# A change to a kernel

A Trainium2 kernel in Tile. Each change is traced through the code before it is run; then its result is given, and at the end why.

## The inputs

From the reference program:

~~~python
D_MODEL = 1024
BATCH = 1
SEQ = 256
DEPTH = 1
D_MIX = D_MODEL
D_A = D_MIX // 2
D_B = D_MIX - D_A
HEAD_CH = 64
N_HEADS_A = D_A // HEAD_CH
N_HEADS_B = D_B // HEAD_CH
CONV_A_WIDTH = 3
CONV_B_WIDTH = 31
D_IN = 3 * D_A + 2 * D_B
N_GROUPS = 4
EXPERTS_PER_GROUP = 8
N_EXPERTS = N_GROUPS * EXPERTS_PER_GROUP
TOP_K_IN_GROUP = 2
D_EXPERT = D_MODEL // 2
EPS = 1e-6
kernel_name = "hybrid_shortconv_conformer_hmoe_encoder"
_drawn_inputs = setup_inputs
def setup_inputs(seed: int = 0) -> dict:
    key = jax.random.key(seed)
    ks = jax.random.split(key, 20)
    f32 = jnp.float32
    nrm = lambda k, shape, scale: jax.random.normal(k, shape, f32) * scale
    L = DEPTH
    return {
        "x": jax.random.normal(ks[0], (BATCH, SEQ, D_MODEL), f32),
        "norm_mix_g": 1.0 + nrm(ks[1], (L, D_MODEL), 0.02),
        "w_in": nrm(ks[2], (L, D_MODEL, D_IN), D_MODEL ** -0.5),
        "conv_a_w": nrm(ks[3], (L, CONV_A_WIDTH, D_A), CONV_A_WIDTH ** -0.5),
        "conv_b_w": nrm(ks[4], (L, CONV_B_WIDTH, D_B), CONV_B_WIDTH ** -0.5),
        "conv_b_bias": nrm(ks[5], (L, D_B), 0.02),
        "ln_b_g": 1.0 + nrm(ks[6], (L, D_B), 0.02),
        "ln_b_b": nrm(ks[7], (L, D_B), 0.02),
        "beta_a": 1.0 + nrm(ks[8], (L, D_A), 0.02),
        "beta_b": 1.0 + nrm(ks[9], (L, D_B), 0.02),
        "w_out": nrm(ks[10], (L, D_MIX, D_MODEL), D_MIX ** -0.5),
        "norm_ffn_g": 1.0 + nrm(ks[11], (L, D_MODEL), 0.02),
        "w_route_group": nrm(ks[12], (L, D_MODEL, N_GROUPS), D_MODEL ** -0.5),
        "b_route_group": nrm(ks[13], (L, N_GROUPS), 0.01),
        "w_route_expert": nrm(ks[14], (L, D_MODEL, N_EXPERTS), D_MODEL ** -0.5),
        "b_route_expert": nrm(ks[15], (L, N_EXPERTS), 0.01),
        "w1": nrm(ks[16], (L, N_EXPERTS, D_MODEL, D_EXPERT), D_MODEL ** -0.5),
        "w3": nrm(ks[17], (L, N_EXPERTS, D_MODEL, D_EXPERT), D_MODEL ** -0.5),
        "w2": nrm(ks[18], (L, N_EXPERTS, D_EXPERT, D_MODEL), D_EXPERT ** -0.5),
        "norm_final_g": 1.0 + nrm(ks[19], (D_MODEL,), 0.02),
    }
def setup_inputs(seed=0):
    import zlib
    import numpy as np
    out = dict(_drawn_inputs(seed))
    spreads = {}
    factors = {'ln_b_g': 3.265,
     'ln_b_b': 3.61,
     'beta_a': 3.465,
     'beta_b': 3.23,
     'norm_ffn_g': 2.863,
     'b_route_group': 8.0,
     'b_route_expert': 4.232,
     'norm_final_g': 2.838}
    for name, (base, spread) in spreads.items():
        noise = np.random.default_rng([zlib.crc32(name.encode()), seed]).standard_normal(out[name].shape)
        drawn = base * np.exp(spread * noise) if base else spread * noise
        out[name] = __import__('jax').numpy.asarray(drawn.astype(out[name].dtype))
    for name, factor in factors.items():
        out[name] = (out[name] * factor).astype(out[name].dtype)
    return out
~~~

## The kernel

This version passes the check below. Parts that the changes do not touch are left out, as marked.

~~~python
from contextlib import ExitStack
import concourse.bass as bass
import concourse.tile as tile
from concourse import mybir
from concourse.bass import ds
from concourse.masks import make_identity
from concourse._compat import with_exitstack
FT = mybir.dt.float32
FR = mybir.dt.float32r
BF = mybir.dt.bfloat16
I32 = mybir.dt.int32
U32 = mybir.dt.uint32
AF = mybir.ActivationFunctionType
OP = mybir.AluOpType
AX = mybir.AxisListType
PSUM = bass.MemoryType.PSUM
P = 128
T = 256
D = 1024
KD = D // P
CM = 512
NB = CM // P
E_ALL = 32
GRP = 4
EPG = E_ALL // GRP
F = 512
KF = F // P
CAP = 64
EPS = 1e-6
NEG = -1e30
BIG = 1024.0
RING = 20
WA, WB = 3, 31
HALO = (WB - 1) // 2
@with_exitstack
def encoder_kernel(ctx, tc, x, norm_mix_g, w_in, conv_a_w, conv_b_w, conv_b_bias, ln_b_g, ln_b_b,
                   beta_a, beta_b, w_out, norm_ffn_g, w_route_group, b_route_group,
                   w_route_expert, b_route_expert, w1, w3, w2, norm_final_g, out):
    nc = tc.nc
    PE, V, S, G = nc.tensor, nc.vector, nc.scalar, nc.gpsimd
    ring = ctx.enter_context(tc.tile_pool(name="ring", bufs=1))
    cst = ctx.enter_context(tc.tile_pool(name="cst", bufs=1))
    pacc = ctx.enter_context(tc.tile_pool(name="pacc", bufs=1, space=PSUM))
    ps = ctx.enter_context(tc.tile_pool(name="ps", bufs=2, space=PSUM))
    mixctx = ExitStack()
    mx = mixctx.enter_context(tc.tile_pool(name="mx", bufs=1))
    mx2 = mixctx.enter_context(tc.tile_pool(name="mx2", bufs=2))
    ctx.enter_context(tc.manual_schedule())
    stream = []
    w_in_v = w_in[0].rearrange("(p k) c -> p k c", k=KD)
    COL = {"i": 0, "b": 1, "c": 2, "v": 3, "g": 4}
    for h in range(2):
        for name in "gv":
            c0 = COL[name] * CM + 256 * h
            stream.append((("in", name, h), w_in_v[:, :, c0:c0 + 256]))
    for name in "cib":
        c0 = COL[name] * CM
        for h in range(2):
            stream.append((("in", name, h), w_in_v[:, 4 * h:4 * h + 4, c0:c0 + CM]))
    w_out_v = w_out[0].rearrange("(b p) d -> p b d", p=P)
    for j in range(4):
        stream.append((("out", j), w_out_v[:, 2 * j:2 * j + 2, :]))
    w1_v = w1[0].rearrange("e (p k) f -> e p k f", k=KD)
    w3_v = w3[0].rearrange("e (p k) f -> e p k f", k=KD)
    w2_v = w2[0].rearrange("e (p k) d -> e p k d", k=KF)
    for pr in range(E_ALL // 2):
        for nm, wv, hk in (("w1", w1_v, 4), ("w3", w3_v, 4), ("w2", w2_v, 2)):
            for h in range(2):
                for e in (2 * pr, 2 * pr + 1):
                    if nm == "w2" and e >= E_ALL - 2:
                        stream.append(((nm, e, h), wv[e][:, :, 512 * h:512 * (h + 1) - 256 * h]))
                    else:
                        stream.append(((nm, e, h), wv[e][:, hk * h:hk * (h + 1), :]))
    for e in (E_ALL - 2, E_ALL - 1):
        stream.append((("w2", e, 2), w2_v[e][:, :, 768:]))
    tiles, owner = {}, {}
    free = [(0, n) for n in range(RING)]
    order, halves = [1000], {}
    nxt = [0]
    def slot(key, dt=FT, name="wt"):
        free.sort()
        owner[key] = free.pop(0)[1]
        return ring.tile([P, 2048], dt, name=name, tag=f"w{owner[key]}")
    def done(*keys, rank=None):
        for key in keys:
            order[0] += 1
            free.append((rank or order[0], owner.pop(key)))
    def both(*keys):
        return [(w, key) for key in keys for w in ("hi", "lo")]
    def fill(upto=None, spare=0):
        while nxt[0] < (len(stream) if upto is None else upto):
            key, src = stream[nxt[0]]
            if key[2:] == (2,):
                tv = halves[key[1]][:, 1]
            elif len(free) <= spare:
                break
            elif src.shape[2] == 256 and key[0] == "w2":
                halves[key[1]] = slot(key).rearrange("p (h a b) -> p h a b", h=2, a=KF)
                tv = halves[key[1]][:, 0]
            else:
                tv = slot(key).rearrange("p (a b) -> p a b", a=src.shape[1])
            nc.sync.dma_start(out=tv, in_=src)
            tiles[key] = tv
            nxt[0] += 1
    NPR = WB + WA + 5
    R_B, R_A, R_BIAS, R_LG, R_LB, R_BA, R_BB = 0, WB, WB + WA, WB + WA + 1, WB + WA + 2, WB + WA + 3, WB + WA + 4
    prow = mx.tile([NPR, CM], FT, name="prow", tag="prow")
    g1 = cst.tile([P, KD], FT, name="g1")
    S.dma_start(out=g1, in_=norm_mix_g.rearrange("o (p k) -> (o p) k", k=KD))
    S.dma_start(out=prow[0:WB], in_=conv_b_w[0])
    S.dma_start(out=prow[R_A:R_A + WA], in_=conv_a_w[0])
    S.dma_start(out=prow[R_BA:R_BA + 1], in_=beta_a)
    S.dma_start(out=prow[R_BB:R_BB + 1], in_=beta_b)
    x1 = cst.tile([P, 2, D], FT, name="x1")
    xv = x[0].rearrange("(h p) d -> p h d", p=P)
# ... lines 116 to 121 left out
    epst = cst.tile([P, 1], FT, name="epst")
    V.memset(epst, EPS)
    warm = cst.tile([P, 1], FT, name="warm")
    S.activation(warm, epst, AF.Sqrt)
    ident = cst.tile([P, P], FT, name="ident")
    make_identity(nc, ident)
    NR = 8 + E_ALL
    g2 = cst.tile([P, KD], FT, name="g2")
    g2r = mx.tile([KD, P], FT, name="g2r")
    wr = cst.tile([P, KD, NR], FT, name="wr")
    brow = cst.tile([1, NR], FT, name="brow")
# ... lines 133 to 136 left out
    gf8 = cst.tile([KD, P], FT, name="gf8")
# ... lines 138 to 144 left out
    onesd = cst.tile([P, P], FT, name="onesd")
    V.memset(onesd, 1.0 / CM)
    hsel = cst.tile([P, 2], FT, name="hsel")
# ... lines 148 to 150 left out
    onerow = cst.tile([1, P], FT, name="onerow")
    V.memset(onerow, 1.0)
    ones_bf = cst.tile([P, P], BF, name="ones_bf")
    V.memset(ones_bf, 1.0)
    tri = cst.tile([P, P], BF, name="tri")
    G.memset(tri, 1.0)
    G.affine_select(out=tri, in_=tri, compare_op=OP.is_gt, fill=0.0, base=0,
                    pattern=[[1, P]], channel_multiplier=-1)
    iota = cst.tile([P, CAP], FT, name="iota")
    G.iota(iota, pattern=[[1, CAP]], base=0, channel_multiplier=0, allow_small_or_imprecise_dtypes=True)
    ioe = cst.tile([P, E_ALL], FT, name="ioe")
    G.iota(ioe, pattern=[[1, E_ALL]], base=0, channel_multiplier=0, allow_small_or_imprecise_dtypes=True)
    gid = cst.tile([P, GRP, EPG], FT, name="gid")
    G.iota(gid, pattern=[[1, GRP], [0, EPG]], base=0, channel_multiplier=0,
           allow_small_or_imprecise_dtypes=True)
    def acc_tiles():
        return [[pacc.tile([P, 512], FT, name=f"acc{a}{b}", tag=f"acc{a}{b}") for b in range(2)]
                for a in range(2)]
    def tmp(n=T):
        return mx2.tile([P, T + 2], FT, name="tmp", bufs=8)[:, 0:n]
    hT = mx.tile([P, KD, T], FT, name="hT", tag="hT")
    ss = cst.tile([P, 2], FT, name="ss")
    r1 = cst.tile([P, 2], FT, name="r1")
    pt = [t for row in acc_tiles() for t in row]
    prb = ps.tile([P, T], FT, name="prb", tag="mm")
    for _ in range(14):
        PE.transpose(prb[:, 0:P], ident, ident)
    rb = tmp()
    for h in range(2):
        jk = mx.tile([P, D], FT, name="jk0", tag="ub")
        V.scalar_tensor_tensor(jk, x1[:, h], 1.0, x1[:, h], op0=OP.mult, op1=OP.mult, accum_out=ss[:, h:h + 1])
        xk = x1[:, h].rearrange("p (d k) -> p k d", k=KD)
        for k in range(KD):
            PE.transpose(pt[k // 2][:, (k % 2) * T + h * P:(k % 2) * T + h * P + P], xk[:, k], ident)
    S.activation(r1, ss, AF.Sqrt, bias=epst, scale=1.0 / D)
    V.reciprocal(r1, r1)
    for h in range(2):
        PE.transpose(prb[:, h * P:(h + 1) * P], r1[:, h:h + 1].to_broadcast([P, P]), ident)
    S.copy(rb, prb)
    for k in range(KD):
        V.scalar_tensor_tensor(hT[:, k], pt[k // 2][:, (k % 2) * T:(k % 2) * T + T], g1[:, k:k + 1], rb,
                               op0=OP.mult, op1=OP.mult)
    ub = mx.tile([P, NB, T + 2 * HALO], FT, name="ub", tag="ub")
    G.memset(ub[:, :, 0:HALO], 0.0)
    G.memset(ub[:, :, T + HALO:], 0.0)
    xhi = slot("xhi", FR, "xhi").rearrange("p (k t) -> p k t", k=KD)
    xlo = slot("xlo", FR, "xlo").rearrange("p (k t) -> p k t", k=KD)
    hi, lo = {}, {}
    def split_hi(key):
        w = tiles[key]
        h_ = slot(("hi", key), FR, "whi").rearrange("p (a b) -> p a b", a=w.shape[1])
        S.copy(h_, w)
        hi[key] = h_
    def split_lo(key, rank, eng=G):
        w = tiles.pop(key)
        l_ = slot(("lo", key), FR, "wlo").rearrange("p (a b) -> p a b", a=w.shape[1])
        eng.tensor_tensor(l_, w, hi[key].bitcast(FT), op=OP.subtract)
        lo[key] = l_
        done(key, rank=rank)
    NPJ = [0]
    def proj(name, b, between=None):
        NPJ[0] += 1
        p = ps.tile([P, T], FT, name="pj", tag=("h", "mm")[NPJ[0] % 2])
        if name in "gv":
            n = [("in", name, b // 2)] * KD
            sl = [(k, slice(b % 2 * P, (b % 2 + 1) * P)) for k in range(KD)]
        else:
            n = [("in", name, k // 4) for k in range(KD)]
            sl = [(k % 4, slice(b * P, (b + 1) * P)) for k in range(KD)]
        if n[0] not in hi:
            for k in range(KD):
                PE.matmul(p, tiles[n[k]][:, sl[k][0], sl[k][1]], hT[:, k], start=(k == 0), stop=(k == KD - 1))
            return p
        for k in range(KD):
            w = hi[n[k]][:, sl[k][0], sl[k][1]]
            PE.matmul(p, w, xhi[:, k], start=(k == 0), stop=False)
            PE.matmul(p, w, xlo[:, k], start=False, stop=False)
        if between:
            between()
        for k in range(KD):
            PE.matmul(p, lo[n[k]][:, sl[k][0], sl[k][1]], xhi[:, k], start=False, stop=(k == KD - 1))
        return p
    y = mx.tile([P, 2 * NB, T], FT, name="y")
    vb = y[:, NB:, :]
    cacc = [pacc.tile([P, 512], FT, name=f"ca{b}", tag=f"acc0{b}") for b in range(2)]
    ready = [False] * NB
    prm = cst.tile([P, NB, NPR], FT, name="prm")
    def conv_one(b):
        a = cacc[b % 2][:, (b // 2) * T:(b // 2) * T + T]
        w = lambda j: prm[:, b, R_B + j:R_B + j + 1]
        V.tensor_scalar(a, ub[:, b, 0:T], w(0), prm[:, b, R_BIAS:R_BIAS + 1], op0=OP.mult, op1=OP.add)
        yield
        for j in range(1, WB):
            V.scalar_tensor_tensor(vb[:, b] if j == WB - 1 else a, ub[:, b, j:j + T], w(j), a,
                                   op0=OP.mult, op1=OP.add)
            yield
# ... lines 247 to 259 left out
    taps = conv_b()
    def run_taps(n):
        for _ in range(n):
            if next(taps, False) is False:
                return
    def sig(p):
        sg = tmp()
        S.activation(sg, p, AF.Sigmoid)
        return sg
    def val(b, sg):
        p = proj("v", b)
        V.tensor_tensor(ub[:, b, HALO:HALO + T], p, sg, op=OP.mult)
        ready[b] = True
    G_, V_, C_, I_, B_ = [[("in", n, h) for h in range(2)] for n in "gvcib"]
    pgt = proj("g", 0)
    S.copy(xhi, hT)
    V.tensor_tensor(xlo, hT, xhi.bitcast(FT), op=OP.subtract)
    sg = sig(pgt)
    pp = ps.tile([P, NB, NPR], FT, name="pp", tag="mm")
# ... lines 279 to 290 left out
    done(G_[0], V_[0], rank=24)
# ... lines 292 to 302 left out
    S.activation(warm, epst, AF.Sqrt)
    done(*both(G_[1], V_[1]), rank=35)
    split_lo(I_[0], 41)
    split_hi(I_[1])
    split_lo(I_[1], 46)
    split_hi(B_[0])
    split_lo(B_[0], 50)
    fill(spare=3)
    ca = mx.tile([P, NB, T], FT, name="ca", tag="hT")
    uas = {}
    def a_in(b):
        ai = tmp()
        S.copy(ai, proj("i", b))
        ua = tmp(T + 2)
        G.memset(ua[:, 0:1], 0.0)
        G.memset(ua[:, T + 1:], 0.0)
        G.tensor_tensor(ua[:, 1:T + 1], ai, ca[:, b], op=OP.mult)
        uas[b] = ua
    def a_conv(b):
        ua = uas.pop(b)
        for j in range(WA):
            t = y[:, b] if j == 0 else tmp()
            S.mul(t, ua[:, j:j + T], prm[:, b, R_A + j:R_A + j + 1])
            if j:
                G.tensor_tensor(y[:, b], y[:, b], t, op=OP.add)
    def a_out(b, between=None):
        V.tensor_tensor(y[:, b], proj("b", b, between), y[:, b], op=OP.mult)
    hst, sqh = {}, {}
    def head_stat(g0, b, first):
        if first:
            if b == 0:
                hst[g0] = ps.tile([P, NB, 2, 2], FT, name="hs", tag="mm")
            sqh[b] = tmp()
            S.activation(sqh[b], y[:, g0 + b], AF.Square)
            return
        for n in (b, b + 1):
            for h in range(2):
                PE.matmul(hst[g0][:, n, h], sqh[n][:, h * P:(h + 1) * P], hsel, start=True, stop=True)
    def head_factor(g0, b0, n, copy):
        rs = mx2.tile([P, NB, 2, 2], FT, name="rs")
        S.activation(rs[:, 0:n], hst[g0][:, b0:b0 + n], AF.Sqrt, bias=epst)
        V.reciprocal(rs[:, 0:n], rs[:, 0:n])
        out_ = []
        for b in range(n):
            rx = tmp().rearrange("p (h a c) -> p h a c", h=2, a=2)
            copy[b](rx, rs[:, b, :, :, None].to_broadcast([P, 2, 2, 64]))
            out_.append(rx)
        return out_
    def head_bcast(*rxs):
        p = ps.tile([P, 2, T], FT, name="hb", tag="h")
        for i, rx in enumerate(rxs):
            for h in range(2):
                PE.transpose(p[:, i, h * P:(h + 1) * P], rx[:, h].rearrange("p a b -> p (a b)"), ident)
        return [p[:, i] for i in range(len(rxs))]
# ... lines 357 to 376 left out
    def a_head(b, n):
        for i, r in enumerate(head_factor(0, b, n, [S.copy] * n)):
            ascale[b + i] = r
    def a_scale(b0):
        for b, p in zip((b0, b0 + 1), head_bcast(ascale[b0], ascale[b0 + 1])):
            t = tmp()
            S.mul(t, p, prm[:, b, R_BA:R_BA + 1])
            G.tensor_tensor(y[:, b], y[:, b], t, op=OP.mult)
    acc1 = [pacc.tile([P, 512], FT, name=f"acc1{b}", tag=f"acc1{b}") for b in range(2)]
    accs = [None, acc1]
    def oproj_a(blk, h, nh):
        w = tiles["out", blk // 2][:, blk % 2, nh * 512:(nh + 1) * 512]
        PE.matmul(accs[h][nh], y[:, blk, h * P:(h + 1) * P], w, start=(blk == 0), stop=False)
    a_out(0)
    run_taps(5)
    a_out(1)
    head_stat(0, 0, True)
    a_conv(3)
    run_taps(5)
    head_stat(0, 1, True)
    a_out(2, lambda: head_stat(0, 0, False))
    run_taps(1)
    a_head(0, 2)
    run_taps(8)
    a_out(3, lambda: a_scale(0))
    split_lo(("out", 2), 71)
    done(*both(*B_), "xhi", "xlo", rank=66)
    yhl = slot("yhl", FR, "yhl").rearrange("p (a b t) -> p a b t", a=2, b=NB)
    yhi, ylo = yhl[:, 0], yhl[:, 1]
    head_stat(0, 2, True)
    oproj_a(0, 1, 0)
    oproj_a(0, 1, 1)
    head_stat(0, 3, True)
    run_taps(4)
    head_stat(0, 2, False)
    a_head(2, 2)
    oproj_a(1, 1, 0)
    oproj_a(1, 1, 1)
    a_scale(2)
    split_lo(("out", 3), 78)
    run_taps(200)
    mu = ps.tile([P, T], FT, name="mu", tag="mm")
    for b in range(NB):
        PE.matmul(mu, onesd, vb[:, b], start=(b == 0), stop=(b == NB - 1))
    fill()
    accs[0] = [pacc.tile([P, 512], FT, name=f"acc0{b}", tag=f"acc0{b}") for b in range(2)]
    rest = [(2, 1, 0), (2, 1, 1), (3, 1, 0), (3, 1, 1)] + [(blk, 0, nh) for blk in range(NB) for nh in range(2)]
    def more(n):
        for _ in range(n):
            if rest:
                oproj_a(*rest.pop(0))
    va = [ps.tile([P, 1], FT, name="va", tag=("mm", "h")[h]) for h in range(2)]
    sqs = ca
    more(1)
    for b in range(NB):
        V.tensor_tensor(vb[:, b], vb[:, b], mu, op=OP.subtract)
        S.activation(sqs[:, b], vb[:, b], AF.Square)
        for h in range(2):
            PE.matmul(va[h], sqs[:, b, h * P:(h + 1) * P], onesd[:, 0:1], start=(b == 0), stop=(b == NB - 1))
    more(1)
    rv = mx2.tile([P, 2], FT, name="rv")
    for h in range(2):
        S.activation(rv[:, h:h + 1], va[h], AF.Sqrt, bias=epst)
    S.activation(warm, epst, AF.Silu)
    V.reciprocal(rv, rv)
    prv = ps.tile([P, T], FT, name="prv", tag="mm")
    for h in range(2):
        PE.transpose(prv[:, h * P:(h + 1) * P], rv[:, h:h + 1].to_broadcast([P, P]), ident)
    more(2)
    hst[NB] = ps.tile([P, NB, 2, 2], FT, name="hs", tag="mm")
# ... lines 447 to 458 left out
    more(1)
    for b in range(NB):
        if b % 2 == 0:
            hbs = head_bcast(rsb[b], rsb[b + 1])
        p = hbs[b % 2]
        V.scalar_tensor_tensor(vb[:, b], vb[:, b], prm[:, b, R_BB:R_BB + 1], p, op0=OP.mult, op1=OP.mult)
        S.copy(yhi[:, b], vb[:, b])
        V.tensor_tensor(ylo[:, b], vb[:, b], yhi[:, b].bitcast(FT), op=OP.subtract)
    more(8)
    done(("out", 0), ("out", 1))
    fill()
    def oproj(blk, h, c0, n):
        o = accs[h][c0 // 512][:, c0 % 512:c0 % 512 + n]
        ts_ = slice(h * P, (h + 1) * P)
        cs = slice(c0, c0 + n)
        wh = hi["out", 2 + blk // 2][:, blk % 2, cs]
        wl = lo["out", 2 + blk // 2][:, blk % 2, cs]
        PE.matmul(o, yhi[:, blk, ts_], wh, start=False, stop=False)
        PE.matmul(o, yhi[:, blk, ts_], wl, start=False, stop=False)
        PE.matmul(o, ylo[:, blk, ts_], wh, start=False, stop=(blk == NB - 1 and (c0 + n) % 512 == 0))
    lg = cst.tile([P, 2, NR], FT, name="lg")
    gm = cst.tile([P, 2, 8], FT, name="gm")
    gi = cst.tile([P, 2, 8], U32, name="gi")
    gf = cst.tile([P, 2], FT, name="gf")
    le = cst.tile([P, 2, E_ALL], FT, name="le")
    gidf = gid.rearrange("p a b -> p (a b)")
    em = cst.tile([P, 2, 8], FT, name="em")
    ei = cst.tile([P, 2, 8], U32, name="ei")
    ef = cst.tile([P, 2, 2], FT, name="ef")
    m1 = cst.tile([P, 2, E_ALL], FT, name="m1")
    m2 = cst.tile([P, 2, E_ALL], FT, name="m2")
    mb = cst.tile([P, 2, E_ALL], BF, name="mb")
    pm = cst.tile([P, 2, E_ALL], FT, name="pm")
    def route(h):
        V.max(gm[:, h], lg[:, h, 0:8])
        V.max_index(gi[:, h], gm[:, h], lg[:, h, 0:8])
        V.tensor_copy(gf[:, h:h + 1], gi[:, h, 0:1])
        V.tensor_scalar(le[:, h], gidf, gf[:, h:h + 1], NEG, op0=OP.not_equal, op1=OP.mult)
        V.tensor_tensor(le[:, h], le[:, h], lg[:, h, 8:NR], op=OP.add)
        V.max(em[:, h], le[:, h])
        V.max_index(ei[:, h], em[:, h], le[:, h])
        V.tensor_copy(ef[:, h], ei[:, h, 0:2])
        V.tensor_scalar(m1[:, h], ioe, ef[:, h, 0:1], None, op0=OP.is_equal)
        V.scalar_tensor_tensor(mb[:, h], ioe, ef[:, h, 1:2], m1[:, h], op0=OP.is_equal, op1=OP.add)
        V.tensor_scalar(pm[:, h], mb[:, h], -BIG, BIG, op0=OP.mult, op1=OP.add)
    pg = ps.tile([P, KD], FT, name="pg", tag="mm")
    PE.transpose(pg, g2r, ident[:KD, :KD])
    V.tensor_tensor(wr, wr, pg[:, :, None].to_broadcast([P, KD, NR]), op=OP.mult)
    bb = cst.tile([P, NR], FT, name="bb")
    pbb = ps.tile([P, NR], FT, name="pbb", tag="mm")
    PE.matmul(pbb, onerow, brow, start=True, stop=True)
    S.copy(bb, pbb)
    r2 = cst.tile([P, 2], FT, name="r2")
    s4 = cst.tile([P, 2, 4], FT, name="s4")
    xT = mx.tile([P, KD, T], FT, name="xT", tag="hT")
    def residual(h, q):
        sl = slice(q * 256, (q + 1) * 256)
        V.tensor_tensor(x1[:, h, sl], accs[h][q // 2][:, q % 2 * 256:q % 2 * 256 + 256], x1[:, h, sl], op=OP.add)
        jk = mx.tile([P, 256], FT, name="jk1", tag="prow")
        S.activation(jk, x1[:, h, sl], AF.Square, accum_out=s4[:, h, q:q + 1])
    def turn_x(h, q, copy):
        p = ps.tile([P, 2, P], FT, name="xtp", tag="h")
        for k in range(2):
            PE.transpose(p[:, k], x1[:, h, (2 * q + k) * P:(2 * q + k + 1) * P], ident)
        copy(xT[:, 2 * q:2 * q + 2, h * P:(h + 1) * P], p)
    def logits(h, q):
        hs = slice(h * P, (h + 1) * P)
        if q == 0:
            pls[h] = ps.tile([P, NR], FT, name="pl", tag="mm")
        for k in range(2 * q, 2 * q + 2):
            PE.matmul(pls[h], xT[:, k, hs], wr[:, k], start=(k == 0), stop=(k == KD - 1))
    def scale2(h):
        V.tensor_reduce(out=ss[:, h:h + 1], in_=s4[:, h], axis=AX.X, op=OP.add)
        S.activation(r2[:, h:h + 1], ss[:, h:h + 1], AF.Sqrt, bias=epst, scale=1.0 / D)
        V.reciprocal(r2[:, h:h + 1], r2[:, h:h + 1])
    def finish(h):
        V.scalar_tensor_tensor(lg[:, h], pls[h], r2[:, h:h + 1], bb, op0=OP.mult, op1=OP.add)
    pls = {}
    def onehot_half(g, pr, h, sc):
        for e in range(2):
            n = 2 * pr + e
            V.tensor_scalar(g[:, h, e * CAP:(e + 1) * CAP], iota, pm[:, h, n:n + 1], sc(h, n),
                            op0=OP.is_equal, op1=OP.mult)
    def oproj_b(h, c0, n, between=None):
        for blk in range(NB):
            oproj(blk, h, c0, n)
            if between and blk == 1:
                between()
        for q in range(c0 // 256, (c0 + n) // 256):
            residual(h, q)
    pos = ps.tile([P, 2, E_ALL], FT, name="pos", tag="mm")
    def slot_of(h):
        if h:
            PE.matmul(pos[:, 1], ones_bf, mb[:, 0], start=True, stop=False)
            PE.matmul(pos[:, 1], tri, mb[:, 1], start=False, stop=True)
        else:
            PE.matmul(pos[:, 0], tri, mb[:, 0], start=True, stop=True)
        V.tensor_tensor(pm[:, h], pos[:, h], pm[:, h], op=OP.add)
    pos = ps.tile([P, 2, E_ALL], FT, name="pos", tag="mm")
    def slot_of(h):
        if h:
            PE.matmul(pos[:, 1], ones_bf, mb[:, 0], start=True, stop=False)
            PE.matmul(pos[:, 1], tri, mb[:, 1], start=False, stop=True)
        else:
            PE.matmul(pos[:, 0], tri, mb[:, 0], start=True, stop=True)
        V.tensor_tensor(pm[:, h], pos[:, h], pm[:, h], op=OP.add)
# ... lines 565 to 574 left out
    def mid():
        logits(0, 2)
        logits(0, 3)
        finish(0)
        route(0)
        turn_x(1, 0, S.copy)
        turn_x(1, 1, S.copy)
# ... lines 582 to 592 left out
    dummy = ps.tile([P, P], FT, name="dummy", tag="h")
    for _ in range(12):
        PE.transpose(dummy, ident, ident)
    onehot_half(gt0, 0, 0, lambda h, n: r2[:, h:h + 1])
    scale2(1)
    finish(1)
    route(1)
    slot_of(1)
    onehot_half(gt0, 0, 1, lambda h, n: r2[:, h:h + 1])
    mixctx.close()
    wk = ctx.enter_context(tc.tile_pool(name="wk", bufs=2))
    def onehot(pr, sc):
        g = wk.tile([P, 2, 2 * CAP], FT, name="gt", bufs=3)
        for h in range(2):
            onehot_half(g, pr, h, sc)
        return g
    def gather_half(xg, g, q):
        p = ps.tile([P, 4, P], FT, name="gp", tag="mm")
        for k in range(4):
            for h in range(2):
                xk = x1[:, h].rearrange("p (d k) -> p k d", k=KD)
                PE.matmul(p[:, k], xk[:, 4 * q + k], g[:, h], start=(h == 0), stop=(h == 1))
        V.tensor_tensor(xg[:, 4 * q:4 * q + 4], p,
                        g2[:, 4 * q:4 * q + 4, None].to_broadcast([P, 4, P]), op=OP.mult)
    def xg_tile():
        return wk.tile([P, KD, 2 * CAP], FT, name="xg")
    xgs = {0: xg_tile()}
# ... lines 620 to 622 left out
    w12 = cst.tile([P, 2, 2], FT, name="w12")
    pe_ = cst.tile([P, 2, GRP], FT, name="pe_")
    psel = cst.tile([P, 2], FT, name="psel")
    ngm = cst.tile([P, 2], FT, name="ngm")
    nem = cst.tile([P, 2], FT, name="nem")
# ... lines 628 to 632 left out
    wsum = cst.tile([P, 2], FT, name="wsum")
    V.tensor_tensor(wsum, w12[:, :, 0], w12[:, :, 1], op=OP.add)
    V.tensor_tensor(wsum, wsum, psel, op=OP.mult)
    V.reciprocal(wsum, wsum)
    cw = cst.tile([P, 2, E_ALL], FT, name="cw")
    V.tensor_tensor(w12, w12, wsum[:, :, None].to_broadcast([P, 2, 2]), op=OP.mult)
    V.tensor_tensor(m2, mb, m1, op=OP.subtract)
    V.tensor_tensor(m2, m2, w12[:, :, 1:2].to_broadcast([P, 2, E_ALL]), op=OP.mult)
    V.tensor_tensor(m1, m1, w12[:, :, 0:1].to_broadcast([P, 2, E_ALL]), op=OP.mult)
    V.tensor_tensor(cw, m1, m2, op=OP.add)
    cnt = ps.tile([P, E_ALL], FT, name="cnt", tag="mm")
    PE.matmul(cnt, ones_bf, mb[:, 0], start=True, stop=False)
    PE.matmul(cnt, ones_bf, mb[:, 1], start=False, stop=True)
    cmax = cst.tile([P, 1], FT, name="cmax")
    V.tensor_reduce(out=cmax, in_=cnt, axis=AX.X, op=OP.max)
    cint = cst.tile([P, 1], I32, name="cint")
    V.tensor_copy(cint, cmax)
    accm = acc_tiles()
    NP = E_ALL // 2
    def spread(g):
        p = ps.tile([P, 2, P], FT, name="gwp", tag="mm")
        for h in range(2):
            PE.transpose(p[:, h], g[:, h], ident)
        gw = wk.tile([P, 2, P], FT, name="gw")
        S.copy(gw, p)
        return gw
    def hidden(pr):
        xg = xgs.pop(pr)
        hs = []
        for nm in ("w1", "w3"):
            p = ps.tile([P, F], FT, name="ph", tag="h")
            for k in range(KD):
                for e in range(2):
                    w = tiles[nm, 2 * pr + e, k // 4]
                    PE.matmul(p[e * CAP:(e + 1) * CAP], xg[:, k, e * CAP:(e + 1) * CAP], w[:, k % 4],
                              start=(k == 0), stop=(k == KD - 1))
                if k % 4 == 3:
                    done(*[(nm, 2 * pr + e, k // 4) for e in range(2)])
                    fill()
            hs.append(p)
            if nm == "w1":
                sl = wk.tile([P, F], FT, name="sl", bufs=1)
                S.activation(sl, p, AF.Silu)
        a = wk.tile([P, F], FT, name="a")
        V.tensor_tensor(a, hs[1], sl, op=OP.mult)
        return a
    def turn(a):
        p = ps.tile([P, KF, P], FT, name="tp", tag="mm")
        ak = a.rearrange("p (f k) -> p k f", k=KF)
        for k in range(KF):
            PE.transpose(p[:, k], ak[:, k], ident)
        at = wk.tile([P, KF, P], FT, name="at")
        V.tensor_copy(at, p)
        return at
    def down(pr, at):
        pn = [ps.tile([P, 512], FT, name="yp", tag="mm") for _ in range(2)]
        for kh in range(2):
            for nh in range(2):
                for k in (2 * kh, 2 * kh + 1):
                    for e in range(2):
                        w = tiles["w2", 2 * pr + e, kh]
                        PE.matmul(pn[nh][e * CAP:(e + 1) * CAP], at[:, k, e * CAP:(e + 1) * CAP],
                                  w[:, k % 2, nh * 512:(nh + 1) * 512], start=(k == 0), stop=(k == KF - 1))
            done(*[("w2", 2 * pr + e, kh) for e in range(2)])
            fill()
        ys = []
        for nh in range(2):
            ysb = wk.tile([P, 512], FT, name="ysb", bufs=3)
            S.copy(ysb, pn[nh])
            ys.append(ysb)
        return ys
    def combine(pr, gw, ys):
        for h in range(2):
            for nh in range(2):
                PE.matmul(accm[h][nh], gw[:, h], ys[nh], start=(pr == 0), stop=(pr == NP - 2))
    def general():
        top = nc.values_load(cint[0:1, 0:1], min_val=0, max_val=T)
        with tc.If(top > CAP):
            cr = wk.tile([P, 2, E_ALL], FT, name="cr", bufs=1)
            V.tensor_scalar(cr, pm, float(CAP), None, op0=OP.is_ge)
            V.tensor_tensor(cr, cr, cw, op=OP.mult)
            cr2 = wk.tile([P, 2, E_ALL], FT, name="cr2", bufs=1)
            tT = slot("tT").rearrange("p (k t) -> p k t", k=KD)
            dg2 = wk.tile([P, 2, P], FT, name="dg2", bufs=1)
            for h in range(2):
                V.tensor_scalar(dg2[:, h], ident, r2[:, h:h + 1], None, op0=OP.mult)
                xk = x1[:, h].rearrange("p (d k) -> p k d", k=KD)
                for k in range(KD):
                    p = ps.tile([P, P], FT, name="ftp", tag="mm")
                    PE.matmul(p, xk[:, k], dg2[:, h], start=True, stop=True)
                    V.tensor_scalar(tT[:, k, h * P:(h + 1) * P], p, g2[:, k:k + 1], None, op0=OP.mult)
            with tc.For_i(0, E_ALL) as e:
                def fetch(wv, k, n):
                    ts = []
                    for h in range(2):
                        tv = slot((k, n, len(owner))).rearrange("p (a b) -> p a b", b=n)
                        nc.sync.dma_start(out=tv, in_=wv[ds(e, 1)][0][:, h * (k // 2):(h + 1) * (k // 2), :])
                        ts.append(tv)
                    return ts
                f1 = fetch(w1_v, KD, F)
                f3 = fetch(w3_v, KD, F)
                f2 = fetch(w2_v, KF, D)
                for h in range(2):
                    hs = []
                    for f in (f1, f3):
                        p = ps.tile([P, F], FT, name="fh", tag="h")
                        for k in range(KD):
                            PE.matmul(p, tT[:, k, h * P:(h + 1) * P], f[k // 4][:, k % 4],
                                      start=(k == 0), stop=(k == KD - 1))
                        hs.append(p)
                    sl = wk.tile([P, F], FT, name="sl", bufs=1)
                    S.activation(sl, hs[0], AF.Silu)
                    a = wk.tile([P, F], FT, name="a")
                    V.scalar_tensor_tensor(a, hs[1], cr[:, h, 0:1], sl, op0=OP.mult, op1=OP.mult)
                    at = turn(a)
                    for nh in range(2):
                        p = ps.tile([P, 512], FT, name="fy", tag="mm")
                        for k in range(KF):
                            PE.matmul(p, at[:, k], f2[k // 2][:, k % 2, nh * 512:(nh + 1) * 512],
                                      start=(k == 0), stop=(k == KF - 1))
                        sl_ = slice(nh * 512, (nh + 1) * 512)
                        V.tensor_tensor(x1[:, h, sl_], p, x1[:, h, sl_], op=OP.add)
                V.tensor_copy(cr2[:, :, 0:E_ALL - 1], cr[:, :, 1:E_ALL])
                V.tensor_copy(cr[:, :, 0:E_ALL - 1], cr2[:, :, 0:E_ALL - 1])
    prev = None
    for pr in range(NP):
        gn = onehot(pr + 1, lambda h, n: r2[:, h:h + 1]) if pr + 1 < NP else None
        gs = onehot(pr, lambda h, n: cw[:, h, n:n + 1])
        if pr + 1 < NP:
            xgs[pr + 1] = xg_tile()
        if pr == NP - 1:
            combine(*prev)
            gw = spread(gs)
        a = hidden(pr)
        if pr < NP - 1:
            if prev is not None:
                combine(*prev)
            else:
                gather_half(xgs[1], gn, 0)
            gw = spread(gs)
        at = turn(a)
        if pr + 1 < NP:
            for q in range(0 if prev is not None else 1, 2):
                gather_half(xgs[pr + 1], gn, q)
        if pr == NP - 2:
            gfb = slot("gfb")[:, 0:D]
            for nh in range(2):
                p = ps.tile([P, 512], FT, name="gfp", tag="mm")
                for k in range(4):
                    PE.matmul(p[:, k * P:(k + 1) * P], ident[0:KD, 4 * nh + k:4 * nh + k + 1].to_broadcast([KD, P]),
                              gf8, start=True, stop=True)
                S.copy(gfb[:, nh * 512:(nh + 1) * 512], p)
        if pr == NP - 1:
            break
        ys = down(pr, at)
        prev = (pr, gw, ys)
        if pr == NP - 2:
            general()
    S.activation(warm, epst, AF.Sqrt)
    for h in range(2):
        for nh in range(2):
            sl = slice(nh * 512, (nh + 1) * 512)
            V.tensor_tensor(x1[:, h, sl], accm[h][nh], x1[:, h, sl], op=OP.add)
    s6 = cst.tile([P, 2, 3], FT, name="s6")
    xo = slot("xo").rearrange("p (h d) -> p h d", h=2)
    for c, (c0, n) in enumerate(((0, 512), (512, 256), (768, 256))):
        sl = slice(c0, c0 + n)
        p = ps.tile([P, n], FT, name="yp", tag="mm")
        for k in range(KF):
            for e in range(2):
                PE.matmul(p[e * CAP:(e + 1) * CAP], at[:, k, e * CAP:(e + 1) * CAP],
                          tiles["w2", 2 * NP - 2 + e, c][:, k], start=(k == 0), stop=(k == KF - 1))
        ysb = wk.tile([P, 512], FT, name="ysb", bufs=3)[:, 0:n]
        S.copy(ysb, p)
        for h in range(2):
            p = pacc.tile([P, n], FT, name="last", tag=f"acc{h}{c % 2}")
            PE.matmul(p, gw[:, h], ysb, start=True, stop=True)
            V.tensor_tensor(x1[:, h, sl], p, x1[:, h, sl], op=OP.add)
            S.activation(xo[:, 0, sl], x1[:, h, sl], AF.Square, accum_out=s6[:, h, c:c + 1])
            if h:
                V.tensor_tensor(xo[:, h, sl], x1[:, h, sl], gfb[:, sl], op=OP.mult)
    V.tensor_reduce(out=ss, in_=s6, axis=AX.X, op=OP.add)
    S.activation(r2, ss, AF.Sqrt, bias=epst, scale=1.0 / D)
    V.reciprocal(r2, r2)
    ov = out[0].rearrange("(h p) d -> p h d", p=P)
    for nh in range(2):
        sl = slice(nh * 512, (nh + 1) * 512)
# ... lines 820 to 823 left out
_INS = ["x", "norm_mix_g", "w_in", "conv_a_w", "conv_b_w", "conv_b_bias", "ln_b_g", "ln_b_b",
        "beta_a", "beta_b", "w_out", "norm_ffn_g", "w_route_group", "b_route_group",
        "w_route_expert", "b_route_expert", "w1", "w3", "w2", "norm_final_g"]
_OUTS = [((1, 256, 1024), "float32")]
def kernel(**inputs):
# ... lines 829 to 834 left out
    for name in _INS:
        a = _np.ascontiguousarray(inputs[name])
        arrays[f"in_{name}_dram"] = a
        args.append(nc.dram_tensor(f"in_{name}_dram", a.shape, mybir.dt.from_np(a.dtype), kind="ExternalInput").ap())
    for i, (shape, dtype) in enumerate(_OUTS):
        dt = mybir.dt.from_np(_np.dtype(dtype))
        args.append(nc.dram_tensor(f"out_{i}_dram", shape, dt, kind="ExternalOutput").ap())
# ... lines 842 to 847 left out
~~~

## The check

Each version is built for the chip and then run in the instruction-level simulator with its race detector on. The run must end, and the outputs must be finite and agree with the reference within bounds. A version can fail by a data race, a semaphore race, a deadlock, NaN or inf, wrong values, a read of memory that it has not written, or a refusal by the build. The simulator fills memory that was never written with NaN and refuses most reads of bytes that still belong to an earlier tile. Tile gives a tile its slot at its first write; tiles of one tag take their slots in the order in which the code first writes them, while other ready work may be reordered; a deadlock over slots is found when the kernel is built.

## Change 1, to the kernel above

~~~diff
--- before.py
+++ after.py
@@ -29,7 +29,7 @@
 EPS = 1e-6
 NEG = -1e30
 BIG = 1024.0
-RING = 20
+RING = 22
 WA, WB = 3, 31
 HALO = (WB - 1) // 2
 @with_exitstack
@@ -44,7 +44,6 @@
     ps = ctx.enter_context(tc.tile_pool(name="ps", bufs=2, space=PSUM))
     mixctx = ExitStack()
     mx = mixctx.enter_context(tc.tile_pool(name="mx", bufs=1))
-    mx2 = mixctx.enter_context(tc.tile_pool(name="mx2", bufs=2))
     ctx.enter_context(tc.manual_schedule())
     stream = []
     w_in_v = w_in[0].rearrange("(p k) c -> p k c", k=KD)
@@ -63,16 +62,18 @@
     w1_v = w1[0].rearrange("e (p k) f -> e p k f", k=KD)
     w3_v = w3[0].rearrange("e (p k) f -> e p k f", k=KD)
     w2_v = w2[0].rearrange("e (p k) d -> e p k d", k=KF)
-    for pr in range(E_ALL // 2):
-        for nm, wv, hk in (("w1", w1_v, 4), ("w3", w3_v, 4), ("w2", w2_v, 2)):
-            for h in range(2):
-                for e in (2 * pr, 2 * pr + 1):
-                    if nm == "w2" and e >= E_ALL - 2:
-                        stream.append(((nm, e, h), wv[e][:, :, 512 * h:512 * (h + 1) - 256 * h]))
-                    else:
-                        stream.append(((nm, e, h), wv[e][:, hk * h:hk * (h + 1), :]))
-    for e in (E_ALL - 2, E_ALL - 1):
-        stream.append((("w2", e, 2), w2_v[e][:, :, 768:]))
+    NP = E_ALL // 2
+    W = {"w1": (w1_v, 4), "w3": (w3_v, 4), "w2": (w2_v, 2)}
+    seq = [(pr, nm) for pr in range(NP - 2) for nm in ("w1", "w3", "w2")]
+    seq += [(pr, nm) for pr in (NP - 2, NP - 1) for nm in ("w1", "w3")] + [(NP - 2, "w2")]
+    for pr, nm in seq:
+        wv, n = W[nm]
+        for h in range(2):
+            for e in (2 * pr, 2 * pr + 1):
+                stream.append(((nm, e, h), wv[e][:, n * h:n * (h + 1), :]))
+    for c, c0, n in ((0, 0, 512), (1, 512, 256), (2, 768, 256)):
+        for e in (E_ALL - 2, E_ALL - 1):
+            stream.append((("w2", e, c), w2_v[e][:, :, c0:c0 + n]))
     tiles, owner = {}, {}
     free = [(0, n) for n in range(RING)]
     order, halves = [1000], {}
@@ -104,7 +105,14 @@
             nxt[0] += 1
     NPR = WB + WA + 5
     R_B, R_A, R_BIAS, R_LG, R_LB, R_BA, R_BB = 0, WB, WB + WA, WB + WA + 1, WB + WA + 2, WB + WA + 3, WB + WA + 4
-    prow = mx.tile([NPR, CM], FT, name="prow", tag="prow")
+    vb = mx.tile([P, NB, T], FT, name="vb")
+    prow = vb.rearrange("p a b -> p (a b)")[0:NPR, 0:CM]
+    s1 = slot("s1")
+    ub = s1[:, 0:NB * (T + 2 * HALO)].rearrange("p (b t) -> p b t", b=NB)
+    n = NB * (T + 2 * HALO)
+    uab = [s1[:, n + i * (T + 2):n + (i + 1) * (T + 2)] for i in range(2)]
+    rb = s1[:, 2048 - T:]
+    s2 = slot("s2").rearrange("p (n t) -> p n t", t=T)
     g1 = cst.tile([P, KD], FT, name="g1")
     S.dma_start(out=g1, in_=norm_mix_g.rearrange("o (p k) -> (o p) k", k=KD))
     S.dma_start(out=prow[0:WB], in_=conv_b_w[0])
@@ -166,18 +174,20 @@
     def acc_tiles():
         return [[pacc.tile([P, 512], FT, name=f"acc{a}{b}", tag=f"acc{a}{b}") for b in range(2)]
                 for a in range(2)]
-    def tmp(n=T):
-        return mx2.tile([P, T + 2], FT, name="tmp", bufs=8)[:, 0:n]
-    hT = mx.tile([P, KD, T], FT, name="hT", tag="hT")
+    ntmp = [0]
+    def tmp():
+        ntmp[0] += 1
+        return s2[:, ntmp[0] % 8]
+    hT = mx.tile([P, KD, T], FT, name="hT")
+    ca, y, xT = hT[:, 0:NB], hT[:, NB:], hT
     ss = cst.tile([P, 2], FT, name="ss")
     r1 = cst.tile([P, 2], FT, name="r1")
     pt = [t for row in acc_tiles() for t in row]
     prb = ps.tile([P, T], FT, name="prb", tag="mm")
     for _ in range(14):
         PE.transpose(prb[:, 0:P], ident, ident)
-    rb = tmp()
     for h in range(2):
-        jk = mx.tile([P, D], FT, name="jk0", tag="ub")
+        jk = s1[:, 0:D]
         V.scalar_tensor_tensor(jk, x1[:, h], 1.0, x1[:, h], op0=OP.mult, op1=OP.mult, accum_out=ss[:, h:h + 1])
         xk = x1[:, h].rearrange("p (d k) -> p k d", k=KD)
         for k in range(KD):
@@ -190,9 +200,11 @@
     for k in range(KD):
         V.scalar_tensor_tensor(hT[:, k], pt[k // 2][:, (k % 2) * T:(k % 2) * T + T], g1[:, k:k + 1], rb,
                                op0=OP.mult, op1=OP.mult)
-    ub = mx.tile([P, NB, T + 2 * HALO], FT, name="ub", tag="ub")
     G.memset(ub[:, :, 0:HALO], 0.0)
     G.memset(ub[:, :, T + HALO:], 0.0)
+    for ua in uab:
+        G.memset(ua[:, 0:1], 0.0)
+        G.memset(ua[:, T + 1:], 0.0)
     xhi = slot("xhi", FR, "xhi").rearrange("p (k t) -> p k t", k=KD)
     xlo = slot("xlo", FR, "xlo").rearrange("p (k t) -> p k t", k=KD)
     hi, lo = {}, {}
@@ -230,8 +242,6 @@
         for k in range(KD):
             PE.matmul(p, lo[n[k]][:, sl[k][0], sl[k][1]], xhi[:, k], start=False, stop=(k == KD - 1))
         return p
-    y = mx.tile([P, 2 * NB, T], FT, name="y")
-    vb = y[:, NB:, :]
     cacc = [pacc.tile([P, 512], FT, name=f"ca{b}", tag=f"acc0{b}") for b in range(2)]
     ready = [False] * NB
     prm = cst.tile([P, NB, NPR], FT, name="prm")
@@ -308,14 +318,11 @@
     split_hi(B_[0])
     split_lo(B_[0], 50)
     fill(spare=3)
-    ca = mx.tile([P, NB, T], FT, name="ca", tag="hT")
     uas = {}
     def a_in(b):
         ai = tmp()
         S.copy(ai, proj("i", b))
-        ua = tmp(T + 2)
-        G.memset(ua[:, 0:1], 0.0)
-        G.memset(ua[:, T + 1:], 0.0)
+        ua = uab[b % 2]
         G.tensor_tensor(ua[:, 1:T + 1], ai, ca[:, b], op=OP.mult)
         uas[b] = ua
     def a_conv(b):
@@ -339,7 +346,7 @@
             for h in range(2):
                 PE.matmul(hst[g0][:, n, h], sqh[n][:, h * P:(h + 1) * P], hsel, start=True, stop=True)
     def head_factor(g0, b0, n, copy):
-        rs = mx2.tile([P, NB, 2, 2], FT, name="rs")
+        rs = mx.tile([P, NB, 2, 2], FT, name="rs", bufs=2)
         S.activation(rs[:, 0:n], hst[g0][:, b0:b0 + n], AF.Sqrt, bias=epst)
         V.reciprocal(rs[:, 0:n], rs[:, 0:n])
         out_ = []
@@ -392,10 +399,9 @@
     a_out(1)
     head_stat(0, 0, True)
     a_conv(3)
-    run_taps(5)
+    run_taps(7)
     head_stat(0, 1, True)
     a_out(2, lambda: head_stat(0, 0, False))
-    run_taps(1)
     a_head(0, 2)
     run_taps(8)
     a_out(3, lambda: a_scale(0))
@@ -407,7 +413,7 @@
     oproj_a(0, 1, 0)
     oproj_a(0, 1, 1)
     head_stat(0, 3, True)
-    run_taps(4)
+    run_taps(6)
     head_stat(0, 2, False)
     a_head(2, 2)
     oproj_a(1, 1, 0)
@@ -415,6 +421,7 @@
     a_scale(2)
     split_lo(("out", 3), 78)
     run_taps(200)
+    done("s1")
     mu = ps.tile([P, T], FT, name="mu", tag="mm")
     for b in range(NB):
         PE.matmul(mu, onesd, vb[:, b], start=(b == 0), stop=(b == NB - 1))
@@ -434,7 +441,7 @@
         for h in range(2):
             PE.matmul(va[h], sqs[:, b, h * P:(h + 1) * P], onesd[:, 0:1], start=(b == 0), stop=(b == NB - 1))
     more(1)
-    rv = mx2.tile([P, 2], FT, name="rv")
+    rv = mx.tile([P, 2], FT, name="rv")
     for h in range(2):
         S.activation(rv[:, h:h + 1], va[h], AF.Sqrt, bias=epst)
     S.activation(warm, epst, AF.Silu)
@@ -465,7 +472,7 @@
         S.copy(yhi[:, b], vb[:, b])
         V.tensor_tensor(ylo[:, b], vb[:, b], yhi[:, b].bitcast(FT), op=OP.subtract)
     more(8)
-    done(("out", 0), ("out", 1))
+    done(("out", 0), ("out", 1), "s2")
     fill()
     def oproj(blk, h, c0, n):
         o = accs[h][c0 // 512][:, c0 % 512:c0 % 512 + n]
@@ -510,12 +517,10 @@
     S.copy(bb, pbb)
     r2 = cst.tile([P, 2], FT, name="r2")
     s4 = cst.tile([P, 2, 4], FT, name="s4")
-    xT = mx.tile([P, KD, T], FT, name="xT", tag="hT")
     def residual(h, q):
         sl = slice(q * 256, (q + 1) * 256)
         V.tensor_tensor(x1[:, h, sl], accs[h][q // 2][:, q % 2 * 256:q % 2 * 256 + 256], x1[:, h, sl], op=OP.add)
-        jk = mx.tile([P, 256], FT, name="jk1", tag="prow")
-        S.activation(jk, x1[:, h, sl], AF.Square, accum_out=s4[:, h, q:q + 1])
+        S.activation(vb[:, q], x1[:, h, sl], AF.Square, accum_out=s4[:, h, q:q + 1])
     def turn_x(h, q, copy):
         p = ps.tile([P, 2, P], FT, name="xtp", tag="h")
         for k in range(2):
@@ -600,9 +605,9 @@
     slot_of(1)
     onehot_half(gt0, 0, 1, lambda h, n: r2[:, h:h + 1])
     mixctx.close()
-    wk = ctx.enter_context(tc.tile_pool(name="wk", bufs=2))
+    wk = ctx.enter_context(tc.tile_pool(name="wk", bufs=1))
     def onehot(pr, sc):
-        g = wk.tile([P, 2, 2 * CAP], FT, name="gt", bufs=3)
+        g = wk.tile([P, 2, 2 * CAP], FT, name="gt", bufs=2)
         for h in range(2):
             onehot_half(g, pr, h, sc)
         return g
@@ -648,12 +653,11 @@
     cint = cst.tile([P, 1], I32, name="cint")
     V.tensor_copy(cint, cmax)
     accm = acc_tiles()
-    NP = E_ALL // 2
-    def spread(g):
+    def spread(g, gw=None):
         p = ps.tile([P, 2, P], FT, name="gwp", tag="mm")
         for h in range(2):
             PE.transpose(p[:, h], g[:, h], ident)
-        gw = wk.tile([P, 2, P], FT, name="gw")
+        gw = wk.tile([P, 2, P], FT, name="gw") if gw is None else gw
         S.copy(gw, p)
         return gw
     def hidden(pr):
@@ -673,15 +677,14 @@
             if nm == "w1":
                 sl = wk.tile([P, F], FT, name="sl", bufs=1)
                 S.activation(sl, p, AF.Silu)
-        a = wk.tile([P, F], FT, name="a")
-        V.tensor_tensor(a, hs[1], sl, op=OP.mult)
-        return a
-    def turn(a):
+        V.tensor_tensor(sl, hs[1], sl, op=OP.mult)
+        return sl
+    def turn(a, at=None):
         p = ps.tile([P, KF, P], FT, name="tp", tag="mm")
         ak = a.rearrange("p (f k) -> p k f", k=KF)
         for k in range(KF):
             PE.transpose(p[:, k], ak[:, k], ident)
-        at = wk.tile([P, KF, P], FT, name="at")
+        at = wk.tile([P, KF, P], FT, name="at") if at is None else at
         V.tensor_copy(at, p)
         return at
     def down(pr, at):
@@ -697,7 +700,7 @@
             fill()
         ys = []
         for nh in range(2):
-            ysb = wk.tile([P, 512], FT, name="ysb", bufs=3)
+            ysb = wk.tile([P, 512], FT, name="ysb", bufs=2)
             S.copy(ysb, pn[nh])
             ys.append(ysb)
         return ys
@@ -708,12 +711,12 @@
     def general():
         top = nc.values_load(cint[0:1, 0:1], min_val=0, max_val=T)
         with tc.If(top > CAP):
-            cr = wk.tile([P, 2, E_ALL], FT, name="cr", bufs=1)
+            gen = slot("gen")
+            cr, cr2 = [gen[:, i * 2 * E_ALL:(i + 1) * 2 * E_ALL].rearrange("p (h e) -> p h e", h=2) for i in range(2)]
+            dg2 = gen[:, 1024:1024 + 2 * P].rearrange("p (h t) -> p h t", h=2)
             V.tensor_scalar(cr, pm, float(CAP), None, op0=OP.is_ge)
             V.tensor_tensor(cr, cr, cw, op=OP.mult)
-            cr2 = wk.tile([P, 2, E_ALL], FT, name="cr2", bufs=1)
             tT = slot("tT").rearrange("p (k t) -> p k t", k=KD)
-            dg2 = wk.tile([P, 2, P], FT, name="dg2", bufs=1)
             for h in range(2):
                 V.tensor_scalar(dg2[:, h], ident, r2[:, h:h + 1], None, op0=OP.mult)
                 xk = x1[:, h].rearrange("p (d k) -> p k d", k=KD)
@@ -742,9 +745,9 @@
                         hs.append(p)
                     sl = wk.tile([P, F], FT, name="sl", bufs=1)
                     S.activation(sl, hs[0], AF.Silu)
-                    a = wk.tile([P, F], FT, name="a")
+                    a = sl
                     V.scalar_tensor_tensor(a, hs[1], cr[:, h, 0:1], sl, op0=OP.mult, op1=OP.mult)
-                    at = turn(a)
+                    at = turn(a, gen[:, 1536:].rearrange("p (k t) -> p k t", k=KF))
                     for nh in range(2):
                         p = ps.tile([P, 512], FT, name="fy", tag="mm")
                         for k in range(KF):
@@ -756,39 +759,37 @@
                 V.tensor_copy(cr[:, :, 0:E_ALL - 1], cr2[:, :, 0:E_ALL - 1])
     prev = None
     for pr in range(NP):
-        gn = onehot(pr + 1, lambda h, n: r2[:, h:h + 1]) if pr + 1 < NP else None
+        last = pr == NP - 1
+        gn = None if last else onehot(pr + 1, lambda h, n: r2[:, h:h + 1])
         gs = onehot(pr, lambda h, n: cw[:, h, n:n + 1])
-        if pr + 1 < NP:
+        if not last:
             xgs[pr + 1] = xg_tile()
-        if pr == NP - 1:
+        a = hidden(pr)
+        if last:
+            break
+        if prev is not None:
             combine(*prev)
-            gw = spread(gs)
-        a = hidden(pr)
-        if pr < NP - 1:
-            if prev is not None:
-                combine(*prev)
-            else:
-                gather_half(xgs[1], gn, 0)
-            gw = spread(gs)
+        else:
+            gather_half(xgs[1], gn, 0)
+        gw = spread(gs)
         at = turn(a)
-        if pr + 1 < NP:
-            for q in range(0 if prev is not None else 1, 2):
-                gather_half(xgs[pr + 1], gn, q)
-        if pr == NP - 2:
-            gfb = slot("gfb")[:, 0:D]
-            for nh in range(2):
-                p = ps.tile([P, 512], FT, name="gfp", tag="mm")
-                for k in range(4):
-                    PE.matmul(p[:, k * P:(k + 1) * P], ident[0:KD, 4 * nh + k:4 * nh + k + 1].to_broadcast([KD, P]),
-                              gf8, start=True, stop=True)
-                S.copy(gfb[:, nh * 512:(nh + 1) * 512], p)
-        if pr == NP - 1:
-            break
-        ys = down(pr, at)
-        prev = (pr, gw, ys)
-        if pr == NP - 2:
-            general()
+        for q in range(0 if prev is not None else 1, 2):
+            gather_half(xgs[pr + 1], gn, q)
+        if pr < NP - 2:
+            prev = (pr, gw, down(pr, at))
+    xl = slot("xl")
+    gwl = spread(gs, xl[:, 0:2 * P].rearrange("p (h t) -> p h t", h=2))
+    atl = turn(a, xl[:, 1024:1024 + KF * P].rearrange("p (k t) -> p k t", k=KF))
     S.activation(warm, epst, AF.Sqrt)
+    gfb = slot("gfb")[:, 0:D]
+    for nh in range(2):
+        p = ps.tile([P, 512], FT, name="gfp", tag="mm")
+        for k in range(4):
+            PE.matmul(p[:, k * P:(k + 1) * P], ident[0:KD, 4 * nh + k:4 * nh + k + 1].to_broadcast([KD, P]),
+                      gf8, start=True, stop=True)
+        S.copy(gfb[:, nh * 512:(nh + 1) * 512], p)
+    general()
+    combine(NP - 2, gw, down(NP - 2, at))
     for h in range(2):
         for nh in range(2):
             sl = slice(nh * 512, (nh + 1) * 512)
@@ -800,13 +801,13 @@
         p = ps.tile([P, n], FT, name="yp", tag="mm")
         for k in range(KF):
             for e in range(2):
-                PE.matmul(p[e * CAP:(e + 1) * CAP], at[:, k, e * CAP:(e + 1) * CAP],
+                PE.matmul(p[e * CAP:(e + 1) * CAP], atl[:, k, e * CAP:(e + 1) * CAP],
                           tiles["w2", 2 * NP - 2 + e, c][:, k], start=(k == 0), stop=(k == KF - 1))
-        ysb = wk.tile([P, 512], FT, name="ysb", bufs=3)[:, 0:n]
+        ysb = wk.tile([P, 512], FT, name="ysb", bufs=2)[:, 0:n]
         S.copy(ysb, p)
         for h in range(2):
             p = pacc.tile([P, n], FT, name="last", tag=f"acc{h}{c % 2}")
-            PE.matmul(p, gw[:, h], ysb, start=True, stop=True)
+            PE.matmul(p, gwl[:, h], ysb, start=True, stop=True)
             V.tensor_tensor(x1[:, h, sl], p, x1[:, h, sl], op=OP.add)
             S.activation(xo[:, 0, sl], x1[:, h, sl], AF.Square, accum_out=s6[:, h, c:c + 1])
             if h:
~~~

### Trace

1. Hunks in order.
- RING goes from 20 to 22 and pool mx2 goes.
- The stream is reordered: w1/w3 of pairs 14 and 15, then w2 of pair 14, then w2 of experts 30/31 in column pieces.
- vb becomes its own tile, with prow as a view of it. Ring slot s1 holds ub, two ua rows, rb and jk0; slot s2 holds eight temporaries.
- ca, y and xT become views of hT. The ua edge memsets move to the start.
- Tap counts move. s1 and s2 are handed back with done. The residual's junk goes into vb.
- wk gets bufs=1 (gt 2, ysb 2). a is written over sl.
- general() uses a slot gen. The last two pairs are restructured, with slot xl holding gwl and atl.

2. Layout of s1: ub takes 4·286 = 1144 columns, ua rows are 1144–1401 and 1402–1659, and rb is 1792–2047. jk covers 0–1023, so it overlaps ub only. jk is written before the halo memsets, in the same tile, so Tile orders the WAW. ub's middle is written by `val`. The ua edges are set once, and only `ua[:, 1:T + 1]` is rewritten. Nothing is read unwritten.

3. Can `uab[b % 2]` lose a live row? a_in(2) must follow a_conv(0), and a_in(3) must follow a_conv(1). Those calls lie in the omitted lines 357 to 376; only a_conv(3) is printed. This stays open.

4. Temporaries: `s2[:, ntmp[0] % 8]` no longer blocks on a live holder, so a ninth call overwrites.
- sqh[0], two tmps in a_conv(3), then sqh[1]: head_stat reads sqh[0] and sqh[1] after four calls.
- a_head(0, 2) makes two, and a_scale reads both through head_bcast before its own `t` is taken.
- The second head group (sqh[2], sqh[3], two factors) is equally short.
- ua and rb no longer consume places.
- For the B heads, four squares and four factors make eight, but the code is partly omitted.
The printed uses close.

5. hT aliasing. Does y's write hit hT while a projection still reads it? ca formerly had tag "hT" in a one-buffer pool, so every hT read already preceded ca's first write. y's first write is in a_conv, after `G.tensor_tensor(ua[:, 1:T + 1], ai, ca[:, b]...)`, hence after ca. xT is written by turn_x, after `more(8)` has finished the oproj_a reads of y and after the va matmuls have read sqs = ca. Closed by program order and tracked WAR edges.

6. y now has four blocks, while head_stat reads `y[:, g0 + b]`. Is it called with g0 = NB and first=True? The printed first=True calls all use g0 = 0. `hst[NB] = ps.tile(...)` allocates by hand what first=True would allocate, which suggests the B squares are made elsewhere. The calls themselves are omitted (447 to 458).

7. vb and prow: prow is rows 0–38, columns 0–511. Its consumer pp feeds prm, which every tap reads, so vb's first write at tap 30 comes later. The junk `vb[:, q]` is written after yhi and ylo have read vb. Closed.

8. Ring in the mixing phase: s1 and s2 hold two of 22 slots, leaving the same 20. `done("s1")` follows run_taps(200), the last ub read; a_conv(3) was earlier. `done(..., "s2")` follows the last printed tmp read, in head_bcast. The next DMA in either slot waits only on earlier instructions.

9. Space is close to the limit, so bytes. The old mx/mx2 phase: prow 2048, hT 8192, ub 4576, y 8192, g2r 512, tmp at least 8·1032 = 8256, rs 128, rv at least 16, which is at least 31920 beside ring and cst. The new ring adds 2·8192 = 16384. New wk: gt 2048, xg 4096, gw 1024, sl 2048, at 2048, ysb 4096, so 15360. Together 31744, below the old peak that fitted with the same cst. New mx is about 4096 + 8192 + 512 + small, lower still. It fits, unless an omitted line adds a wk tile.

10. One-buffer wk tiles.
- xg: xgs[pr+1] is created before hidden(pr), but its first write is in gather_half after hidden(pr) has read the old one.
- gw: combine(*prev) precedes spread(gs).
- at: down(pr−1) precedes turn(pr).
- sl: turn(pr) precedes hidden(pr+1).
- gt: gn and gs are both read in their own trip.
- ysb: both are read by combine before the next down.
No slot cycle appears.

11. Last trips. At pr = 14: combine(13), spread into gw, turn into at, gather for 15, no down. At pr = 15: hidden, then break; gw, at and gs stay intact. spread and turn fill xl columns 0–255 and 1024–1535. general passes its own `gen[:, 1536:]` to turn, so `at` survives until down(14). combine(14) has `stop=(pr == NP - 2)` true, and trips 0 to 14 each combine once. x1 changes in general only after the last gather.

12. Ring at the end: after hidden(15), w2 holds 4 slots for pair 14, 2 for c=0 and 2 for the halves, leaving 14 of 22. xl, gfb, gen, tT and six fetches take 10. xo comes after four more return. The stream has w1/w3 of 15 before w2 of 14, the order of need. Piece c=1 creates `halves[e]` before c=2 reads it.

13. gen: cr columns 0–63, cr2 64–127, dg2 1024–1279, at 1536–2047, disjoint. cr2's last column is never read. The in-place VectorE products take at most one PSUM input each. The loop's back edge is a full barrier by default, so reuse across trips is ordered.

14. Tap moves: from `a_out(0)` on, the total before the drain is 26 instead of 23, on VectorE only, and run_taps(200) still precedes mu.

15. No fault found in the printed lines. The riskiest access is the eight-place s2 rotation, closed in the printed uses by each value being read within eight calls. The one-buffer xg is closed by hidden(pr) preceding gather_half. The doubt left is in omitted lines (ua order, y indexing). The forecast is a pass.

Verdict before the run: it passes the check (chance of passing: 80 in 100).

### Result

The version passed the check.

## Why change 1 passed

A near version deadlocked:

~~~text
DeadlockException: Deadlock detected!
Tile at_3401 (needed by I-3296, BassTileConditionalBlock from kernel.py::713) is waiting for a slot of tag 'at' (without tag= or offset=, a tile's tag is its name) of pool 'wk' (bufs=1); all of that tag's slots are held by at_3193.
If the tiles on a line above must be live at the same time, raise bufs= for their tag or give some of them another tag.
  line 843, in kernel: with _tile.TileContext(nc) as tc:
~~~

From that version to this one:

~~~diff
--- before.py
+++ after.py
@@ -748,5 +748,5 @@
                     a = sl
                     V.scalar_tensor_tensor(a, hs[1], cr[:, h, 0:1], sl, op0=OP.mult, op1=OP.mult)
-                    at = turn(a)
+                    at = turn(a, gen[:, 1536:].rearrange("p (k t) -> p k t", k=KF))
                     for nh in range(2):
                         p = ps.tile([P, 512], FT, name="fy", tag="mm")
~~~

The weak place is `at` of pair 14. `wk` now has `bufs=1`, and `turn(a)` in the trip for `NP - 2` fills the only `at` slot. Its reader, `down(NP - 2, at)`, is written after `general()`. That slot must therefore stay held across the whole `tc.If(top > CAP)` block.

The line that keeps this right is `at = turn(a, gen[:, 1536:].rearrange(...))`. With it, `turn` takes no new `at` tile. It writes columns 1536 to 2047 of `gen`, clear of `cr`, `cr2` and `dg2`.

The near version has `turn(a)` there instead. Its message says that `at_3401`, needed by a `BassTileConditionalBlock`, waits for tag `at` of pool `wk` while `at_3193` holds the slot. `at_3193` is likely pair 14's tile. The block waits for a release that comes only after `down`, which the code writes behind the block.

The rule comes from the message and the stated slot behaviour, and the block is scheduled as one unit. The build fails whatever `top` is, so nothing reaches a chip. The earlier kernel was protected by `down(pr, at)` standing before `general()`.

The trace in hindsight. The forecast was right. Step 11 decided it: it quotes that general "passes its own `gen[:, 1536:]` to turn", so pair 14's `at` survives until `down`. Step 13's column ranges for `gen` recount correctly.

One clause of step 11 is false: "trips 0 to 14 each combine once". Trip 0 has `prev` None and combines nothing. Pairs 0 to 14 are combined once each, in trips 1 to 14 and once after the loop. Step 10's "gn and gs are both read in their own trip" also fails for the last trip: its `gs` is read by `spread(gs, ...)` after the `break`. This is harmless, because no later `gt` tile is taken.

Steps 3, 4 and 6 rested partly on left-out lines (`ua` order, B-head temporaries, indexing of `y`). Step 12's 14 free slots assume that left-out code returned the other owners. The pass settles those doubts for the tested inputs; whether the `If` body ran is not shown. Step 15 named the `s2` rotation as riskiest, while the near version broke at `at`.

To carry over. When a change under `tc.manual_schedule()` cuts a pool to one buffer and moves a tile's last reader behind a conditional block, check every helper called inside the block for a new tile of the same tag; such a tile waits for a release that only comes after the block.
